# Transformer layer: two gated FFNs around windowed attention and causal pooling

A Trainium2 kernel in Tile, and a series of changes to it. Each change is traced through the code, then its result is given.

The kernel runs a gated FFN, a mixer of sliding-window attention and four windowed pooling groups, an output projection and a second gated FFN over 512 tokens of width 1024. The main matrix products run on the tensor engine as three F32R products of hi and lo parts, and each FFN combines block products with sums of blocks. `Weights` loads raw weights into `big` tiles and splits them into six `hi` and six `lo` slots of pool `wp`, on whichever engines `W.hi` and `W.lo` name. Activations live in `h` slots, PSUM banks and a few shared tags such as `sg2`, where a tile's slot returns after its last access. The framework derives the waits between engines, while `manual_schedule` keeps the named engines in the order of the code, so a slot must be released by work that does not stand behind its request.

## The inputs

The reference program's inputs, by name, type and shape:

~~~text
x: float32 [1, 512, 1024]
positions: int32 [1, 512]
ffn1_pre: float32 [1, 1024]
ffn1_w_gu: float32 [1, 1024, 5632]
ffn1_w_down: float32 [1, 2816, 1024]
ffn1_post: float32 [1, 1024]
mix_pre: float32 [1, 1024]
w_in: float32 [1, 1024, 1280]
w_pool: float32 [1, 4, 128, 128]
pool_scale: float32 [1, 512]
sinks: float32 [1, 8]
g_pool: float32 [1, 512]
g_attn: float32 [1, 512]
w_out: float32 [1, 1024, 1024]
mix_post: float32 [1, 1024]
ffn2_pre: float32 [1, 1024]
ffn2_w_gu: float32 [1, 1024, 5632]
ffn2_w_down: float32 [1, 2816, 1024]
ffn2_post: float32 [1, 1024]
~~~

## The kernel

This version passes the check below. Parts that the changes do not touch are left out, as marked.

~~~python
from contextlib import ExitStack, contextmanager
import numpy as np
import concourse.bass as bass
import concourse.tile as tile
from concourse import mybir
from concourse._compat import with_exitstack
from concourse.masks import make_identity
F32 = mybir.dt.float32
BF16 = mybir.dt.bfloat16
F32R = mybir.dt.float32r
I32 = mybir.dt.int32
AF = mybir.ActivationFunctionType
ALU = mybir.AluOpType
AX = mybir.AxisListType
PSUM = bass.MemoryType.PSUM
P = 128
S = 512
D = 1024
NT = S // P
KD = D // P
FF = 2816
KF = FF // P
HD = 64
NH = 8
NKV = 2
PW = 512
NG = 4
WINDOWS = (2, 4, 8, 16)
ROT = 16
EPS = 1e-6
NEG = -1e30
CH = 256
NCH = FF // CH
TAIL = 4
PRODUCTS = (1, 5, 6, 3, 7, 2, 4)
BLOCKS = {1: (0, 0), 2: (1, 0), 3: (1, 1)}
CW = 256 + 16 * NG + 8
WB = 6
AB = 8
HB = 24
BIG = 8
AHEAD = 3
LAG = 1
SUMS = 10
WARM = 14
def shape_consts():
    c = np.zeros((P, CW), np.float32)
    i, j = np.arange(P)[:, None], np.arange(2 * P)[None, :]
    diff = i + P - j
    c[:, :256] = np.where((diff >= 0) & (diff < P), 0.0, NEG)
    for g, w in enumerate(WINDOWS):
        n = np.minimum(np.arange(16) + 1, w)
        c[:, 256 + 16 * g : 272 + 16 * g] = (np.float32(w) / n.astype(np.float32))[None, :]
    e = -np.arange(0, ROT, 2, dtype=np.float32) / np.float32(ROT)
    c[:, -8:] = np.power(np.float32(500000.0), e)[None, :]
    return c
# ... lines 57 to 61 left out
):
    nc = tc.nc
    cp = ctx.enter_context(tc.tile_pool(name="cp", bufs=1))
    ap = ctx.enter_context(tc.tile_pool(name="ap", bufs=AB))
    wp = ctx.enter_context(tc.tile_pool(name="wp", bufs=WB))
    wk = ctx.enter_context(tc.tile_pool(name="wk", bufs=3))
    sm = ctx.enter_context(tc.tile_pool(name="sm", bufs=4))
    banks_of, slots_of = {}, {}
    def use_banks(name, bufs):
        if banks_of:
            banks_of["stack"].close()
        banks_of["stack"] = ExitStack()
        banks_of["pool"] = banks_of["stack"].enter_context(
            tc.tile_pool(name=name, bufs=bufs, space=PSUM, reuse_waits="tile")
        )
    def use_slots(name, bufs):
        if slots_of:
            slots_of["stack"].close()
        slots_of["stack"] = ExitStack()
        slots_of["pool"] = slots_of["stack"].enter_context(
            tc.tile_pool(name=name, bufs=bufs, reuse_waits="tile")
        )
# ... lines 84 to 87 left out
    E = mybir.EngineType
    def in_order():
        return tc.manual_schedule(engines={E.PE, E.DVE, E.Activation, E.Pool})
    def bank(name):
        return banks_of["pool"].tile([P, 512], F32, tag="ps", name=name)
    def bank_pair(name):
        return banks_of["pool"].tile([P, 2, 512], F32, tag="pd", name=name)
    def slot(name, shape=(P, 512), dtype=F32):
        return slots_of["pool"].tile(list(shape), dtype, tag="h", name=name)
    def big(name, shape=(P, D)):
        return wk.tile(list(shape), F32, tag="big", bufs=BIG, name=name)
    class Weights:
        def __init__(self):
            self.loads, self.todo, self.raw, self.parts, self.index = [], [], {}, {}, {}
            self.loaded = self.made = 0
            self.run_ahead = 1
            self.hi, self.lo = nc.scalar, nc.vector
            self.open = {}
        def add_load(self, key, src, shape):
            self.loads.append((key, src if isinstance(src, list) else [(slice(0, P), src)], shape))
            return len(self.loads)
        def add(self, name, make, need=None, into=None):
            self.index[name] = len(self.todo)
            self.todo.append((name, need or len(self.loads), make, into))
        def load_to(self, n):
            while self.loaded < min(n, len(self.loads)):
                key, src, shape = self.loads[self.loaded]
                self.raw[key] = big(f"{key}_raw", shape)
                for at, part in src:
                    nc.sync.dma_start(self.raw[key][at], part)
                self.loaded += 1
        def split(self, name, shape):
            hi = wp.tile(list(shape), F32R, tag="hi", name=f"{name}_hi")
            lo = wp.tile(list(shape), F32R, tag="lo", name=f"{name}_lo")
            return hi, lo
        def make_to(self, n):
            while self.made < min(n, len(self.todo)):
# ... lines 125 to 140 left out
                self.made += 1
        def more(self, n):
            self.make_to(self.made + n)
        def put(self, hi, lo):
            self.hi, self.lo = hi, lo
            self.more(1)
        def get(self, name, ahead=AHEAD):
            self.make_to(self.index[name] + 1 + ahead)
            return self.parts[name]
    W = Weights()
    def add_plain(key, src, shape):
        W.add_load(key, src, shape)
        W.add(key, lambda: W.raw[key])
    def add_gate_up(name, w_gu, c):
        def block(m, kh):
            c0 = m * FF + c * CH
            src = w_gu[0, kh * 512 : (kh + 1) * 512, c0 : c0 + CH]
            return src.rearrange("(k p) c -> p k c", p=P)
# ... lines 159 to 177 left out
        def plus(to, x, y):
            nc.vector.tensor_tensor(raw[key[to]], raw[key[x]], raw[key[y]], ALU.add)
            return raw[key[to]]
        def s1():
            raw[key["s1"]] = big(f"{key['s1']}", shape)
            plus("s1", "c", "d")
            plus("c", "a", "c")
            return raw[key["s1"]]
# ... lines 186 to 204 left out
    dram = ctx.enter_context(tc.tile_pool(name="dram", bufs=1, space=bass.MemoryType.DRAM))
    wsums = {
        name: {i: dram.tile([FF // 2, 512], F32, name=f"{name}_t{i}") for i in (5, 6, 7, 4)}
# ... lines 208 to 222 left out
    def add_in(name, c0, w, kk):
        for q in range(KD // kk):
            src = w_in[0, q * kk * P : (q + 1) * kk * P, c0 : c0 + w]
            add_plain(f"{name}{q}", src.rearrange("(k p) c -> p k c", p=P), [P, kk, w])
    xs = [cp.tile([P, D], F32, name=f"x{t}") for t in range(NT)]
    def load_x(t):
        nc.sync.dma_start(xs[t], x[0, t * P : (t + 1) * P, :])
# ... lines 230 to 235 left out
    warm = cp.tile([1, 2], F32, name="warm")
    nc.vector.memset(warm, 0.0)
    nc.scalar.activation(warm, warm, AF.Silu)
    ident = cp.tile([P, P], F32, name="ident")
    make_identity(nc, ident)
    half = cp.tile([P, 1], F32, name="half")
    nc.gpsimd.memset(half, -0.5)
    ones = cp.tile([P, 1], F32, name="ones")
    nc.gpsimd.memset(ones, 1.0)
    rows = wk.tile([12, P], F32, tag="sqs", bufs=2, name="rows")
    cols = cp.tile([P, 12], F32, name="cols")
    COL = {"ps": 0, "gp": 4, "ga": 8}
    def col(nm, k):
        return cols[:, COL[nm] + k : COL[nm] + k + 1]
    add_ffn("f1", ffn1_w_gu, ffn1_w_down)
# ... lines 251 to 268 left out
    def gain(src, name):
        g = big(name)
        nc.sync.dma_start(g, src[0:1, :].to_broadcast([P, D]))
        return g
    def power(ms, name):
        r = sm.tile([P, 1], F32, tag="r", name=f"r_{name}")
        nc.gpsimd.tensor_tensor(r, ms, half, ALU.pow)
        return r
    def mean_square(ss2, eps, name):
        ms = sm.tile([P, 1], F32, tag="ms", name=f"ms_{name}")
        nc.vector.scalar_tensor_tensor(ms, ss2[:, 0:1], eps, ss2[:, 1:2], ALU.add, ALU.add)
        return ms
    def squares(parts, mult, name, split=False):
        ss2 = sm.tile([P, 2], F32, tag="ss2", name=f"ss2_{name}")
        for n in range(2):
            if n == 1 and split:
                junk = wk.tile([P, 512], F32, tag="sg2", bufs=2, name=f"j_{name}{n}")
                nc.vector.tensor_tensor_reduce(
                    junk, parts[n], parts[n], mult * mult, 0.0, ALU.mult, ALU.add, ss2[:, 1:2]
                )
                continue
            junk = wk.tile([P, 512], BF16, tag="junk", bufs=1, name=f"j_{name}{n}")
            nc.scalar.activation(junk, parts[n], AF.Square, scale=mult, accum_out=ss2[:, n : n + 1])
        return ss2
    def mm3(ps, wl, xr, first, last, open_=False):
        (wh, wlo), (xh, xlo) = wl, xr
        nc.tensor.matmul(ps, wh, xh, start=first, stop=False, skip_group_check=open_)
        nc.tensor.matmul(ps, wh, xlo, start=False, stop=False, skip_group_check=open_)
        nc.tensor.matmul(ps, wlo, xh, start=False, stop=last, skip_group_check=open_)
    def act_pair(name, shape=(P, 2, S)):
        hi = ap.tile(list(shape), F32R, tag="ahi", name=f"{name}_hi")
        lo = ap.tile(list(shape), F32R, tag="alo", name=f"{name}_lo")
        return hi, lo
    ROOT = 1.0 / 32.0
    def sizes(t, name, split=False):
        return squares([xs[t][:, :512], xs[t][:, 512:]], ROOT, f"{name}{t}", split)
    def scaled(t, r, g, name, between=lambda: None, xn=None):
        xn = xn or [slot(f"xn_{name}{t}{n}") for n in range(2)]
        for n in range(2):
            at = slice(n * 512, (n + 1) * 512)
            nc.vector.scalar_tensor_tensor(xn[n], xs[t][:, at], r, g[n], ALU.mult, ALU.mult)
            if n == 0:
                between()
        return xn
    def pre_norm(t, g, name, xn=None):
        r = power(mean_square(sizes(t, name), EPS, f"{name}{t}"), f"{name}{t}")
        return scaled(t, r, g, name, xn=xn)
# ... lines 316 to 331 left out
    def halves(g):
        return g[:, :512], g[:, 512:]
    def post_norm(t, parts, tmp, g, scale, name, dst=None):
        ss2 = squares(parts, ROOT / scale, f"{name}{t}")
        r = power(mean_square(ss2, EPS / (scale * scale), f"{name}{t}"), f"{name}{t}")
        for n in range(2):
            at = slice(n * 512, (n + 1) * 512)
            nc.vector.tensor_tensor(tmp[n], parts[n], g[:, at], ALU.mult)
        for n in range(2):
            at = slice(n * 512, (n + 1) * 512)
            nc.vector.scalar_tensor_tensor(xs[t][:, at], tmp[n], r, xs[t][:, at], ALU.mult, ALU.add)
            if dst is not None:
                nc.sync.dma_start(dst[:, at], xs[t][:, at])
    def quarters(name):
        parts = {(kh, th): act_pair(f"{name}b{kh}{th}", (P, 4, 256)) for kh in range(2) for th in range(2)}
        full = {
            (kh, th): [slot(f"{name}f{kh}{th}{q}", (P, 2, 256)) for q in range(2)]
            for kh in range(2) for th in range(2)
        }
        return parts, full
    def turned(t, kh, xn, name):
        ps = bank(f"tr_{name}{t}{kh}")
        for k in range(4):
            nc.tensor.transpose(
                ps[:, k * P : (k + 1) * P], xn[kh][:, k * P : (k + 1) * P], ident
            )
        return ps.rearrange("p (k t) -> p k t", k=4)
    def evacuate(src, t, kh, xq):
        at = slice((t % 2) * P, (t % 2 + 1) * P)
        hi, lo = xq[0][kh, t // 2]
        nc.scalar.mul(hi[:, :, at], src, -1.0)
        nc.vector.scalar_tensor_tensor(
            lo[:, :, at], src, -1.0, hi[:, :, at].bitcast(F32), ALU.mult, ALU.subtract
        )
    def keep(src, t, kh, xq):
        at = slice((t % 2) * P, (t % 2 + 1) * P)
        for q in range(2):
            nc.scalar.mul(xq[1][kh, t // 2][q][:, :, at], src[:, 2 * q : 2 * q + 2, :], -1.0)
    def transposes_ffn(t, xn, xq, name):
        for kh in range(2):
            src = turned(t, kh, xn, name)
            evacuate(src, t, kh, xq)
            keep(src, t, kh, xq)
    def token_sums(xq, name):
# ... lines 376 to 393 left out
        return out
    def product_late(ps, w, xt, first, last):
        for k in range(4):
            nc.tensor.matmul(ps, w[0][:, k], xt[0][:, k], start=first and k == 0, stop=False)
            nc.tensor.matmul(ps, w[1][:, k], xt[0][:, k], start=False, stop=False)
        for k in range(4):
            nc.tensor.matmul(ps, w[0][:, k], xt[1][:, k], start=False, stop=last and k == 3)
    def product(pair, half, w, xt, first=True, last=True):
        for j in range(2):
            at = slice(j * P, (j + 1) * P)
            for k in range(4):
                mm3(
                    pair[:, j, half], (w[0][:, k, at], w[1][:, k, at]), (xt[0][:, k], xt[1][:, k]),
                    first and k == 0, last and k == 3, True,
                )
    @contextmanager
    def behind(instructions):
        with ExitStack() as stack:
            for ins in instructions:
                stack.enter_context(tc.issue_after(ins))
            yield
    def gate_up(name, xq, hs, between):
        banks = {}
        def block(i):
            th, m, j = i // 4, (i // 2) % 2, i % 2
            if th == 0:
                banks[m, j] = bank(f"{name}_c{m}{j}")
            for kh in range(2):
                between(i, kh)
                product_late(
                    banks[m, j][:, th * 256 : (th + 1) * 256], W.get(f"{name}_c{m}{j}{kh}", 0),
                    xq[0][kh, th], kh == 0, kh == 1,
                )
# ... lines 427 to 437 left out
        for g in range(0, NCH, 4):
            nq = min(4, NCH - g)
            hs.append(pool.tile([P, 4, nq, 256], F32, tag=f"h{nq}", bufs=NCH // nq if nq == 4 else 1, name=f"{name}_h{g}"))
        for j in range(2):
            sg = wk.tile([P, 2, 256], F32, tag="sg2", bufs=2, name=f"{name}_s0{j}")
# ... lines 443 to 448 left out
        def h_of(c):
            return [hs[c // 4][:, half::2, c % 4] for half in range(2)]
# ... lines 451 to 453 left out
        def operand(name):
            with behind(on_act[-LAG:][:1] + on_dve[-LAG:][:1]):
                return W.get(name)
        def multiply(px, h, sg):
            on_dve.append(nc.vector.tensor_tensor(h[0], px[:, :, a], sg[:, :, a], ALU.mult).ins)
            nc.vector.tensor_tensor(h[1], h[1], sg[:, :, b], ALU.mult)
        steps = sum_steps(name, {"f1": ffn1_w_down, "f2": ffn2_w_down}[name])
        def sum_some(c):
            tick = sm.tile([P, 1], F32, tag="r", name=f"{name}_k{c}")[:1]
            then = nc.gpsimd.tensor_copy(tick, hs[(c - 1) // 4][:1, 0, (c - 1) % 4, :1]).ins
            with behind([then]):
                for to, part, op in steps[:SUMS]:
                    nc.gpsimd.dma_start(to, part, accum_op=op, max_dma_last_dim=2048)
            del steps[:SUMS]
        def finish():
            px, w, h, sg = last
            product(px, a, w, xs_[4], False)
            multiply(px, h, sg)
        for c in range(1, NCH):
# ... lines 473 to 476 left out
            sg = wk.tile([P, 2, S], F32, tag="sg2", bufs=2, name=f"{name}_s{c}")
# ... lines 478 to 502 left out
        on_act.append(nc.scalar.copy(h[0], px[:, :, a]).ins)
        nc.vector.tensor_tensor(h[0], pz[:, :, b], h[0], ALU.add)
        on_dve.append(nc.vector.tensor_tensor(h[0], h[0], sg[:, :, a], ALU.mult).ins)
        use_banks(f"{name}_banks", 8)
        return begin, [on_act[-1], on_dve[-1]]
    def down_proj(name, hs, ends, g_post, between, done):
        forms = {}
        def form(i, g):
            a11, a21, a12, a22 = (hs[g][:, f] for f in range(4))
            if i == 5:
                nc.vector.tensor_tensor(a21, a22, a21, ALU.subtract)
            elif i == 6:
                nc.vector.scalar_tensor_tensor(a11, a21, -1.0, a11, ALU.mult, ALU.subtract)
            elif i == 3:
                nc.vector.scalar_tensor_tensor(a21, a11, -1.0, a12, ALU.mult, ALU.subtract)
            elif i == 7:
                nc.vector.scalar_tensor_tensor(a11, a11, -1.0, a22, ALU.mult, ALU.subtract)
            src = {1: a11, 5: a21, 6: a11, 3: a21, 7: a11, 2: a12, 4: a22}[i]
            hi, lo = act_pair(f"{name}e{i}{g}", src.shape)
            nc.scalar.copy(hi, src)
            nc.vector.tensor_tensor(lo, src, hi.bitcast(F32), ALU.subtract)
            forms[i, g] = hi, lo
        ys, zs_, xs_ = ([bank(f"{name}_{b}{t}") for t in range(2)] for b in "yzx")
        fresh = {1: xs_, 5: ys, 2: zs_}
        into = {**fresh, 6: xs_, 3: ys, 7: xs_, 4: xs_}
        kept = {}
        def multiply(i, n, w, blocks=(0, 1)):
            for q in range(2 * n, min(2 * n + 2, NCH)):
                hh, hl = forms[i, q // 4]
                for t in blocks:
                    at = (slice(None), q % 4, slice(t * P, (t + 1) * P))
                    mm3(
                        into[i][t], (hh[at], hl[at]), tuple(part[:, q % 2] for part in w),
                        i in fresh and q == 0, q == NCH - 1, True,
                    )
        def put_away(i):
            if i in (1, 5):
                kept[i] = wk.tile([P, 2, 512], F32, tag="sg2", bufs=2, name=f"{name}_p{i}")
                for t in range(2):
                    nc.scalar.copy(kept[i][:, t], into[i][t])
            elif i == 6:
                kept[i] = [slots_of["pool"].tile([P, 512], F32, tag="k", bufs=2, name=f"{name}_p6{t}") for t in range(2)]
                for t in range(2):
                    nc.scalar.copy(kept[i][t], xs_[t])
            for t in range(2):
                if i == 3:
                    nc.vector.scalar_tensor_tensor(kept[6][t], ys[t], -1.0, kept[6][t], ALU.mult, ALU.subtract)
                elif i == 7:
                    nc.vector.scalar_tensor_tensor(kept[5][:, t], xs_[t], -1.0, kept[5][:, t], ALU.mult, ALU.subtract)
                elif i == 2:
                    nc.vector.tensor_tensor(kept[1][:, t], zs_[t], kept[1][:, t], ALU.add)
        def normed(t):
            first = kept[1][:, t] if t < 2 else xs_[t - 2]
            second = kept[6][t] if t < 2 else kept[5][:, t - 2]
            dst = out[0, t * P : (t + 1) * P, :] if name == "f2" else None
            tmp = slots_of["pool"].tile([P, 512], F32, tag="k", bufs=2, name=f"{name}_n{t}") if t >= 2 else first
            post_norm(t, [first, second], [tmp, second], g_post, 0.5, f"{name}po", dst)
            done(t)
        NW = (NCH + 1) // 2
# ... lines 562 to 584 left out
        if name == "f1":
            W.run_ahead = 3
            W.more(2)
        for t in range(2):
            for n, w in enumerate(tail):
# ... lines 590 to 592 left out
            if t and name == "f1":
                W.more(2)
            normed(t + 2)
            if t == 0:
                between(0)
        use_slots(f"{name}_end", HB)
    xq = quarters("f1")
    zero = slot("zero", (P, 512), BF16)
    nc.vector.memset(zero, 0.0)
    spare = bank("spare")
    def idle_work(n):
        for _ in range(n):
            nc.tensor.matmul(spare, zero[:, :P], zero, start=True, stop=True)
    idle_work(WARM)
    early = {}
    def size_of(t, split=False):
        early["ss", t] = sizes(t, "a", split)
    def root_of(t):
        early["r", t] = power(mean_square(early["ss", t], EPS, f"a{t}"), f"a{t}")
    def norm(t, between=lambda: None):
        early["x", t] = scaled(t, early["r", t], g1, "a", between)
    def turn_x(t):
        for kh in range(2):
            early[t, kh] = turned(t, kh, early["x", t], "f1")
    def first_steps(i, kh):
        if (i, kh) == (0, 0):
            size_of(0, True)
            root_of(0)
            norm(0, lambda: (size_of(1, True), root_of(1)))
            turn_x(0)
            norm(1)
            turn_x(1)
            for t in range(2):
                for h in range(2):
                    evacuate(early[t, h], t, h, xq)
                    if h == 0:
                        W.put(nc.scalar, nc.gpsimd)
            for _ in range(2):
                W.put(nc.scalar, nc.gpsimd)
            for h in range(2):
                keep(early[0, h], 0, h, xq)
            size_of(2)
            for _ in range(2):
                W.put(nc.vector, nc.vector)
            root_of(2)
            W.put(nc.vector, nc.vector)
            norm(2)
            for h in range(2):
                keep(early[1, h], 1, h, xq)
            size_of(3)
            root_of(3)
            W.put(nc.vector, nc.gpsimd)
            norm(3)
        if (i, kh) == (3, 0):
# ... lines 647 to 667 left out
    cst = cp.tile([P, CW], F32, name="cst")
    nc.sync.dma_start(cst, consts)
    mask = cst[:, :256]
    posi = sm.tile([P, NT], I32, tag="posi", bufs=1, name="posi")
    nc.sync.dma_start(posi, positions.rearrange("o (t p) -> p (o t)", p=P))
    posf = sm.tile([P, NT], F32, tag="posf", bufs=1, name="posf")
# ... lines 674 to 676 left out
    TR = [P, NT, 8]
    def trig(name):
        return cp.tile(TR, F32, name=name)
    ang, kk, red, cosT, sinT = (trig(n) for n in ("ang", "kk", "red", "cosT", "sinT"))
    nc.vector.tensor_tensor(
        ang, posf[:, :, None].to_broadcast(TR), cst[:, None, CW - 8 :].to_broadcast(TR), ALU.mult
    )
    MAGIC = 12582912.0
# ... lines 685 to 687 left out
    c3 = float(np.float32(two_pi - c1 - c2))
    nc.vector.tensor_scalar(kk, ang, float(1.0 / two_pi), MAGIC, ALU.mult, ALU.add)
    nc.vector.tensor_scalar(kk, kk, MAGIC, None, ALU.subtract)
    nc.vector.scalar_tensor_tensor(red, kk, -c1, ang, ALU.mult, ALU.add)
    nc.vector.scalar_tensor_tensor(red, kk, -c2, red, ALU.mult, ALU.add)
    nc.vector.scalar_tensor_tensor(red, kk, -c3, red, ALU.mult, ALU.add)
    nc.vector.tensor_scalar(red, red, 3.1415925, -3.1415925, ALU.min, ALU.max)
    nc.scalar.activation(sinT, red, AF.Sin)
    nc.vector.tensor_scalar(kk, red, -1.0, None, ALU.mult)
    nc.vector.tensor_tensor(kk, kk, red, ALU.max)
    nc.vector.tensor_scalar(kk, kk, -1.0, float(np.pi / 2), ALU.mult, ALU.add)
    nc.scalar.activation(cosT, kk, AF.Sin)
    late.close()
    snk = cp.tile([P, NH], F32, name="snk")
    nc.sync.dma_start(snk, sinks[0:1, :].to_broadcast([P, NH]))
    xT2 = []
    xns = {}
    def done1(t):
        xn = ap.tile([P, 2, 512], F32, tag=("ahi", "alo")[t % 2], name=f"xn_b{t}")
        xns[t] = pre_norm(t, g3, "b", [xn[:, n] for n in range(2)])
    def between1(t):
        if t == 0:
            xT2.extend(act_pair(f"xT2_{i}") for i in range(4))
        transposes(t, xns[t], xT2, "mx")
    pcols = bank("pcols")
    nc.tensor.transpose(pcols[:, :12], rows, ident[:12, :12])
    nc.vector.tensor_copy(cols, pcols[:, :12])
    nc.vector.tensor_tensor(cols[:, 4:8], cols[:, 0:4], cols[:, 4:8], ALU.mult)
    down_proj("f1", hs, ends, g2, between1, done1)
    def project(ps, t, nm, per):
        for k in range(KD):
            xh, xl = xT2[k // 2]
            at = (slice(None), k % 2, slice(t * P, (t + 1) * P))
            w = W.get(f"{nm}{k // per}", 0)
            mm3(ps, (xh[at], xl[at]), (w[0][:, k % per], w[1][:, k % per]), k == 0, k == KD - 1)
    kTh, kTl = slot("kTh", dtype=F32R), slot("kTl", dtype=F32R)
    vh, vl = slot("vh", (P, NT, P), F32R), slot("vl", (P, NT, P), F32R)
    zs, qT, scored, probs, ra, ds, outs = {}, {}, {}, {}, {}, {}, {}
    osq = {}
    def qkv_block(t, between):
        pq = bank(f"pq{t}")
        project(pq, t, "wq", 2)
        between()
        pkv = bank(f"pkv{t}")
        project(pkv[:, :256], t, "wkv", 4)
        z = big(f"z{t}", (P, 768))
        zs[t] = (z, pq, pkv)
    def qkv_out(t):
# ... lines 736 to 739 left out
        )
        nc.scalar.copy(z[:, 512:], pkv[:, :256])
        nc.scalar.copy(vh[:, t], z[:, 640:])
        rot = z[:, :640].rearrange("p (h d) -> p h d", d=HD)[:, :, :ROT]
        rot = rot.rearrange("p h (a f) -> p h a f", a=2)
        RS = [P, NH + NKV, 2, 8]
        a = wk.tile(RS, F32, tag="ra", bufs=1, name=f"ra{t}")
        b = wk.tile(RS, F32, tag="rb", bufs=1, name=f"rb{t}")
        nc.gpsimd.tensor_tensor(a, rot, cosT[:, t, None, None, :].to_broadcast(RS), ALU.mult)
        nc.gpsimd.tensor_tensor(b, rot, sinT[:, t, None, None, :].to_broadcast(RS), ALU.mult)
        nc.gpsimd.tensor_tensor(rot[:, :, 0], a[:, :, 0], b[:, :, 1], ALU.subtract)
        nc.gpsimd.tensor_tensor(rot[:, :, 1], a[:, :, 1], b[:, :, 0], ALU.add)
        nc.gpsimd.tensor_tensor(vl[:, t], z[:, 640:], vh[:, t].bitcast(F32), ALU.subtract)
    def turn(t):
        z, _, _ = zs.pop(t)
        pk, pq = bank(f"tk{t}"), bank(f"tq{t}")
        at = slice(t * P, (t + 1) * P)
        nc.tensor.transpose(pk[:, :P], z[:, 512:640], ident)
        for j in range(4):
            nc.tensor.transpose(pq[:, j * P : (j + 1) * P], z[:, j * P : (j + 1) * P], ident)
        nc.scalar.copy(kTh[:, at], pk[:, :P])
        nc.vector.tensor_tensor(kTl[:, at], pk[:, :P], kTh[:, at].bitcast(F32), ALU.subtract)
        qh, ql = slot(f"qh{t}", dtype=F32R), slot(f"ql{t}", dtype=F32R)
        nc.scalar.copy(qh, pq)
        nc.vector.tensor_tensor(ql, pq, qh.bitcast(F32), ALU.subtract)
        qT[t] = (qh, ql)
    def scores(t):
        qh, ql = qT.pop(t)
        nk = 256 if t else 128
        k0 = (t - 1) * P if t else 0
        banks = []
        for v in range(NKV):
            rows = slice(HD * v, HD * (v + 1))
            ka = (rows, slice(k0, k0 + nk))
            for i in range(2):
                ps = bank(f"s{t}{v}{i}")
                for j in range(2):
                    qa = (rows, slice((2 * i + j) * P, (2 * i + j + 1) * P))
                    mm3(ps[:, j * 256 : j * 256 + nk], (qh[qa], ql[qa]), (kTh[ka], kTl[ka]), True, True)
                banks.append(ps)
        scored[t] = (banks, nk)
    def tops(t, parts=(0, 1)):
        if 0 in parts:
            banks, nk = scored[t]
            m = sm.tile([P, NH], F32, tag="m", bufs=2, name=f"m{t}")
            scored[t] = (banks, nk, m, [])
        banks, nk, m, sc = scored[t]
        for i in range(2 * parts[0], 2 * parts[-1] + 2):
            st = slot(f"st{t}{i}", (P, 2, 256))
            for j in range(2):
                h = 2 * i + j
                nc.vector.tensor_tensor_reduce(
                    st[:, j, :nk], banks[i][:, j * 256 : j * 256 + nk], mask[:, 256 - nk :], 1.0,
                    snk[:, h : h + 1], ALU.add, ALU.max, m[:, h : h + 1],
                )
                sc.append(st[:, j, :nk])
        if 1 not in parts:
            return
        nm = sm.tile([P, NH], F32, tag="nm", bufs=2, name=f"nm{t}")
        nc.vector.tensor_scalar(nm, m, -1.0, None, ALU.mult)
        es = sm.tile([P, NH], F32, tag="es", bufs=2, name=f"es{t}")
        nc.vector.tensor_tensor(es, snk, nm, ALU.add)
        scored[t] = (sc, nm, es)
    def exps(t, half):
        if half == 0:
            sc, nm, es = scored[t]
            nc.scalar.activation(es, es, AF.Exp)
            ls = sm.tile([P, NH], F32, tag="ls", bufs=2, name=f"ls{t}")
            scored[t] = (sc, nm, es, ls)
        sc, nm, es, ls = scored[t]
        for h in range(4 * half, 4 * half + 4):
            nc.scalar.activation(
                sc[h], sc[h], AF.Exp, bias=nm[:, h : h + 1], accum_out=ls[:, h : h + 1]
            )
    def normalise(t):
        sc, _, es, ls = scored.pop(t)
        nc.vector.tensor_tensor(ls, ls, es, ALU.add)
        nc.vector.reciprocal(ls, ls)
        for h in range(NH):
            nc.vector.tensor_scalar(sc[h], sc[h], ls[:, h : h + 1], None, ALU.mult)
        probs[t] = sc
        outs[t] = slot(f"o{t}", (P, 4, P))
    def turn_probs(t, v):
        parts = []
        for kb in range(2 if t else 1):
            pt = bank(f"pt{t}{v}{kb}")
            for j in range(4):
                nc.tensor.transpose(
                    pt[:, j * P : (j + 1) * P], probs[t][4 * v + j][:, kb * P : (kb + 1) * P], ident
                )
            ph, pl = slot(f"ph{t}{v}{kb}", dtype=F32R), slot(f"pl{t}{v}{kb}", dtype=F32R)
            nc.scalar.copy(ph, pt)
            nc.vector.tensor_tensor(pl, pt, ph.bitcast(F32), ALU.subtract)
            parts.append((ph, pl))
        probs[t, v] = parts
    def values(t, v):
        po = bank(f"o{t}{v}")
        parts = probs.pop((t, v))
        for kb, pp_ in enumerate(parts):
            va = (slice(None), t - len(parts) + 1 + kb, slice(v * HD, (v + 1) * HD))
            mm3(po[:HD, :], (vh[va], vl[va]), pp_, kb == 0, kb == len(parts) - 1)
        o = outs[t]
        nc.scalar.copy(o[v * HD : (v + 1) * HD], po[:HD, :].rearrange("p (j t) -> p j t", j=4))
        if v == 1:
            osq[t] = wk.tile([P, 4, P], F32, tag="sg2", bufs=2, name=f"osq{t}")
            nc.scalar.activation(osq[t], o, AF.Square)
            (nc.vector if t == 3 else nc.gpsimd).tensor_tensor(
                o, o, cols[:, 8:12, None].to_broadcast([P, 4, P]), ALU.mult
            )
    def attn_out(t):
        o = outs[t]
        at = slice(t * P, (t + 1) * P)
        sqs = wk.tile([P, P], F32, tag="sqs", bufs=2, name=f"osqs{t}")
        nc.vector.tensor_reduce(sqs, osq[t].rearrange("p k t -> p t k"), AX.X, ALU.add)
        osq[t] = sqs
        for i in range(2):
            hi, lo = yT[2 + i]
            nc.scalar.copy(hi[:, :, at], o[:, 2 * i : 2 * i + 2, :])
            nc.vector.tensor_tensor(
                lo[:, :, at], o[:, 2 * i : 2 * i + 2, :], hi[:, :, at].bitcast(F32), ALU.subtract
            )
    def attn_rms(t):
        pss = bank(f"oss{t}")
        nc.tensor.matmul(pss[:, 0:1], osq.pop(t), ones, start=True, stop=True)
        r = sm.tile([P, 1], F32, tag="ra", name=f"ra{t}")
        ms = sm.tile([P, 1], F32, tag="ms", name=f"msa{t}")
        nc.vector.tensor_scalar(ms, pss[:, 0:1], 1.0 / PW, EPS, ALU.mult, ALU.add)
        nc.gpsimd.tensor_tensor(r, ms, half, ALU.pow)
        ra[t] = r
    def pool_in(g):
        ps = bank(f"pu{g}")
        for k in range(KD):
            wh, wl = W.get(f"wu{k // 2}", 0)
            at = (slice(None), k % 2, slice(g * P, (g + 1) * P))
            xh, xl = xT2[k // 2]
            mm3(ps, (wh[at], wl[at]), (xh[:, k % 2], xl[:, k % 2]), k == 0, k == KD - 1)
            if k == KD // 2 - 1:
                yield
        ds[g] = ps
        yield
    def pool_sums(g):
        u = slot(f"u{g}")
        nc.scalar.copy(u, ds[g])
        win = big(f"win{g}", (P, 2, S))
        cur = u
        for i in range(g + 1):
            n = 1 << i
            nxt = win[:, i % 2]
            nc.gpsimd.tensor_tensor(nxt[:, n:], cur[:, n:], cur[:, : S - n], ALU.add)
            nc.gpsimd.tensor_copy(nxt[:, :n], cur[:, :n])
            cur = nxt
        nc.gpsimd.tensor_tensor(
            cur[:, :16], cur[:, :16], cst[:, 256 + 16 * g : 272 + 16 * g], ALU.mult
        )
        ds[g] = (cur, u)
    def pool_mid(g):
        cur, u = ds[g]
        nc.vector.scalar_tensor_tensor(u, cur, 1.0 / WINDOWS[g], u, ALU.mult, ALU.subtract)
        dh, dl = slot(f"dh{g}", dtype=F32R), slot(f"dl{g}", dtype=F32R)
        nc.vector.tensor_copy(dh, u)
        nc.vector.tensor_tensor(dl, u, dh.bitcast(F32), ALU.subtract)
        ds[g] = (dh, dl)
    def pool_out(g, first=False):
        py = bank(f"py{g}")
        mm3(py, (wph[:, g], wpl[:, g]), ds.pop(g), True, True)
        hi, lo = yT[g // 2]
        sc = col("gp", g)
        nc.scalar.activation(hi[:, g % 2], py, AF.Copy, scale=sc)
        sq = sqp if first else wk.tile([P, S], F32, tag="sg2", bufs=2, name=f"sqp{g}")
        nc.scalar.activation(sq, py, AF.Square, scale=col("ps", g))
        nc.vector.scalar_tensor_tensor(
            lo[:, g % 2], py, sc, hi[:, g % 2].bitcast(F32), ALU.mult, ALU.subtract
        )
        if not first:
            nc.vector.tensor_tensor(sqp, sqp, sq, ALU.add)
    wpr = wk.tile([P, NG, P], F32, tag="sg2", bufs=2, name="wpr")
    nc.sync.dma_start(wpr, w_pool[0].rearrange("g c d -> c g d"))
    wph, wpl = slot("wph", (P, NG, P), F32R), slot("wpl", (P, NG, P), F32R)
    yT = [None, None] + [act_pair(f"yT{i}") for i in (2, 3)]
    pi = [pool_in(g) for g in range(NG)]
    def run(g):
        next(pi[g])
    def mixer():
        nc.scalar.copy(wph, wpr)
        nc.gpsimd.tensor_tensor(wpl, wpr, wph.bitcast(F32), ALU.subtract)
        qkv_block(0, lambda: None)
        qkv_out(0)
# ... lines 927 to 930 left out
        W.run_ahead = 2
        W.lo = nc.gpsimd
        qkv_block(2, lambda: (scores(0), tops(0), turn(1), exps(0, 0), exps(0, 1)))
        qkv_out(2)
        normalise(0)
        qkv_block(3, lambda: (W.more(2), scores(1), tops(1), turn(2), exps(1, 0)))
        W.more(2)
        turn_probs(0, 0)
        turn_probs(0, 1)
# ... lines 940 to 952 left out
        attn_out(0)
        run(2)
        scores(3)
        exps(2, 1)
        tops(3, (0,))
        values(1, 0)
        turn_probs(1, 1)
        normalise(2)
        tops(3, (1,))
        run(2)
        values(1, 1)
        pool_sums(2)
        W.hi = nc.vector
        turn_probs(2, 0)
        attn_out(1)
        exps(3, 0)
        pool_mid(3)
        run(1)
        W.more(1)
        attn_rms(0)
        values(2, 0)
        turn_probs(2, 1)
        exps(3, 1)
        normalise(3)
        run(1)
        pool_sums(1)
        yT[0:2] = [act_pair(f"yT{i}") for i in (0, 1)]
        pool_out(3, True)
        values(2, 1)
        turn_probs(3, 0)
        attn_rms(1)
        attn_out(2)
        W.more(1)
        pool_mid(2)
        run(0)
        values(3, 0)
        turn_probs(3, 1)
        run(0)
        pool_sums(0)
        W.more(2)
        pool_out(2)
        values(3, 1)
        pool_mid(1)
        pool_mid(0)
        attn_rms(2)
        attn_out(3)
    sqp = slot("sqp")
    def pool_rms():
        pss = bank("pss")
        for t in range(NT):
            nc.tensor.matmul(
                pss[:, t : t + 1], sqp[:, t * P : (t + 1) * P], ones, start=True, stop=True
            )
        msp = sm.tile([P, NT], F32, tag="msp", bufs=1, name="msp")
        nc.vector.tensor_scalar(msp, pss[:, :NT], 1.0 / PW, EPS, ALU.mult, ALU.add)
        nc.gpsimd.tensor_tensor(rpt, msp, half.to_broadcast([P, NT]), ALU.pow)
    rpt = sm.tile([P, NT], F32, tag="rpt", bufs=1, name="rpt")
    hm = {(t, n): slot(f"hm{t}{n}") for n in range(2) for t in range(NT)}
    g4 = gain(mix_post, "g4")
    g5 = halves(gain(ffn2_pre, "g5"))
    def gather(t, n, grp):
        ps = bank(f"po{n}{t}{grp}")
        at = slice(t * P, (t + 1) * P)
        for i in range(4):
            k = 4 * grp + i
            yh, yl = yT[k // 2]
            wh, wl = W.get(f"wo{n}{k // 2}", 0)
            mm3(
                ps, (yh[:, k % 2, at], yl[:, k % 2, at]), (wh[:, k % 2], wl[:, k % 2]), i == 0, i == 3,
            )
        return ps
    sums = {t: sm.tile([P, 2], F32, tag="mss", name=f"mss{t}") for t in range(NT)}
    def attn_part(t, n, ps):
        nc.scalar.activation(hm[t, n], ps, AF.Copy, scale=ra[t])
    def pool_part(t, n, ps, between=lambda: None):
        nc.vector.scalar_tensor_tensor(hm[t, n], ps, rpt[:, t : t + 1], hm[t, n], ALU.mult, ALU.add)
        junk = wk.tile([P, 512], BF16, tag="junk", bufs=1, name=f"j_mo{n}{t}")
        nc.scalar.activation(junk, hm[t, n], AF.Square, scale=ROOT, accum_out=sums[t][:, n : n + 1])
        between()
        nc.gpsimd.tensor_tensor(hm[t, n], hm[t, n], g4[:, n * 512 : (n + 1) * 512], ALU.mult)
    later, xq2 = {}, []
    def root_late(t):
        later["r", t] = power(mean_square(later["ss", t], EPS, f"c{t}"), f"c{t}")
    def normed(t):
        later["x", t] = scaled(t, later["r", t], g5, "c")
    def turn_late(t):
        for kh in range(2):
            later[t, kh] = turned(t, kh, later["x", t], "f2")
        for kh in range(2):
            evacuate(later[t, kh], t, kh, xq2)
    def keep_late(t):
        for kh in range(2):
            keep(later[t, kh], t, kh, xq2)
    def output():
        W.hi, W.lo = nc.vector, nc.gpsimd
        W.run_ahead = 1
        for t in range(3):
            attn_part(t, 0, gather(t, 0, 1))
            if t:
                pool_out(2 - t)
        last = gather(3, 0, 1)
        attn_rms(3)
        attn_part(3, 0, last)
        pool_rms()
        W.lo = nc.vector
        W.more(2)
        for t in range(NT):
            if t == 1:
                W.more(2)
            pool_part(t, 0, gather(t, 0, 0))
        W.more(2)
        for t in range(NT):
            attn_part(t, 1, gather(t, 1, 1))
            if t == 2:
                xq2.extend(quarters("f2"))
            if t >= 2:
                turn_late(t - 2)
            if t:
                later["ss", t - 1] = sizes(t - 1, "c")
            if t >= 2:
                keep_late(t - 2)
            pool_part(t, 1, gather(t, 1, 0), (lambda: root_late(t - 1)) if t else (lambda: None))
            if t:
                normed(t - 1)
            rr = power(mean_square(sums[t], EPS, f"mo{t}"), f"mo{t}")
            for n in range(2):
                at = slice(n * 512, (n + 1) * 512)
                nc.vector.scalar_tensor_tensor(
                    xs[t][:, at], hm[t, n], rr, xs[t][:, at], ALU.mult, ALU.add
                )
    def last_steps(i, kh):
        if (i, kh) == (0, 0):
            mixer()
            output()
            later["ss", 3] = sizes(3, "c")
            W.put(nc.vector, nc.vector)
            W.put(nc.vector, nc.gpsimd)
            root_late(3)
            W.put(nc.vector, nc.vector)
            normed(3)
            W.put(nc.vector, nc.gpsimd)
        if (i, kh) == (1, 0):
            turn_late(2)
            keep_late(2)
        if (i, kh) == (3, 0):
            turn_late(3)
            keep_late(3)
    hs2 = []
    ends = gate_up("f2", xq2, hs2, last_steps)
    g6 = gain(ffn2_post, "g6")
    down_proj("f2", hs2, ends, g6, lambda t: None, lambda t: None)
_INS = [
    "x", "positions", "ffn1_pre", "ffn1_w_gu", "ffn1_w_down", "ffn1_post", "mix_pre", "w_in",
# ... lines 1106 to 1108 left out
def kernel(**inputs):
    import concourse.bacc as _bacc
    from concourse.bass_utils import run_bass_kernel_spmd as _run
    nc = _bacc.Bacc("TRN2", target_bir_lowering=False, num_devices=1, dynamic_dma_scratch_size=1024)
    arrays, args = {}, []
    for name in _INS:
        a = np.ascontiguousarray(inputs[name])
        arrays[f"in_{name}"] = a
        args.append(nc.dram_tensor(f"in_{name}", a.shape, mybir.dt.from_np(a.dtype), kind="ExternalInput").ap())
    c = shape_consts()
    arrays["shape_consts"] = c
    args.append(nc.dram_tensor("shape_consts", c.shape, F32, kind="ExternalInput").ap())
    args.append(nc.dram_tensor("out_0", (1, S, D), F32, kind="ExternalOutput").ap())
    with tile.TileContext(nc, schedule_with_timeline_sim=True) as tc:
        with tc.manual_schedule(engines={mybir.EngineType.PE}):
            trunk_layer(tc, *args)
# ... lines 1125 to 1127 left out
~~~

## The check

Each version is built for the chip and then run in the instruction-level simulator with its race detector on. The run must end, and the outputs must be finite and agree with the reference within bounds. A version can fail by a data race (a PSUM bank conflict among them), a semaphore race, a deadlock, NaN or inf, wrong values, a read of memory that it has not written, or a refusal by the build. The simulator fills memory that was never written with NaN and refuses most reads of bytes that still belong to an earlier tile. Tile gives a tile its slot at its first write; tiles of one tag take their slots in the order in which the code first writes them, while other ready work may be reordered; a deadlock over slots is found when the kernel is built.

## Change 1, to the kernel above

This one passes the check and is taken as given; some later changes start from it.

~~~diff
--- before.py
+++ after.py
@@ -843,24 +843,19 @@
         if v == 1:
             osq[t] = wk.tile([P, 4, P], F32, tag="sg2", bufs=2, name=f"osq{t}")
             nc.scalar.activation(osq[t], o, AF.Square)
-            (nc.vector if t == 3 else nc.gpsimd).tensor_tensor(
-                o, o, cols[:, 8:12, None].to_broadcast([P, 4, P]), ALU.mult
-            )
     def attn_out(t):
         o = outs[t]
         at = slice(t * P, (t + 1) * P)
-        sqs = wk.tile([P, P], F32, tag="sqs", bufs=2, name=f"osqs{t}")
-        nc.vector.tensor_reduce(sqs, osq[t].rearrange("p k t -> p t k"), AX.X, ALU.add)
-        osq[t] = sqs
-        for i in range(2):
-            hi, lo = yT[2 + i]
-            nc.scalar.copy(hi[:, :, at], o[:, 2 * i : 2 * i + 2, :])
-            nc.vector.tensor_tensor(
-                lo[:, :, at], o[:, 2 * i : 2 * i + 2, :], hi[:, :, at].bitcast(F32), ALU.subtract
-            )
+        for k in range(4):
+            hi, lo = (part[:, k % 2, at] for part in yT[2 + k // 2])
+            g = col("ga", k)
+            nc.scalar.activation(hi, o[:, k], AF.Copy, scale=g)
+            nc.vector.scalar_tensor_tensor(lo, o[:, k], g, hi.bitcast(F32), ALU.mult, ALU.subtract)
     def attn_rms(t):
         pss = bank(f"oss{t}")
-        nc.tensor.matmul(pss[:, 0:1], osq.pop(t), ones, start=True, stop=True)
+        sq = osq.pop(t)
+        for k in range(4):
+            nc.tensor.matmul(pss[:, 0:1], sq[:, k], ones, start=k == 0, stop=k == 3)
         r = sm.tile([P, 1], F32, tag="ra", name=f"ra{t}")
         ms = sm.tile([P, 1], F32, tag="ms", name=f"msa{t}")
         nc.vector.tensor_scalar(ms, pss[:, 0:1], 1.0 / PW, EPS, ALU.mult, ALU.add)
@@ -896,7 +891,7 @@
         cur, u = ds[g]
         nc.vector.scalar_tensor_tensor(u, cur, 1.0 / WINDOWS[g], u, ALU.mult, ALU.subtract)
         dh, dl = slot(f"dh{g}", dtype=F32R), slot(f"dl{g}", dtype=F32R)
-        nc.vector.tensor_copy(dh, u)
+        nc.scalar.copy(dh, u)
         nc.vector.tensor_tensor(dl, u, dh.bitcast(F32), ALU.subtract)
         ds[g] = (dh, dl)
     def pool_out(g, first=False):
@@ -962,7 +957,7 @@
         run(2)
         values(1, 1)
         pool_sums(2)
-        W.hi = nc.vector
+        W.lo = nc.vector
         turn_probs(2, 0)
         attn_out(1)
         exps(3, 0)
@@ -1029,7 +1024,7 @@
         junk = wk.tile([P, 512], BF16, tag="junk", bufs=1, name=f"j_mo{n}{t}")
         nc.scalar.activation(junk, hm[t, n], AF.Square, scale=ROOT, accum_out=sums[t][:, n : n + 1])
         between()
-        nc.gpsimd.tensor_tensor(hm[t, n], hm[t, n], g4[:, n * 512 : (n + 1) * 512], ALU.mult)
+        nc.vector.tensor_tensor(hm[t, n], hm[t, n], g4[:, n * 512 : (n + 1) * 512], ALU.mult)
     later, xq2 = {}, []
     def root_late(t):
         later["r", t] = power(mean_square(later["ss", t], EPS, f"c{t}"), f"c{t}")
@@ -1044,7 +1039,7 @@
         for kh in range(2):
             keep(later[t, kh], t, kh, xq2)
     def output():
-        W.hi, W.lo = nc.vector, nc.gpsimd
+        W.hi, W.lo = nc.scalar, nc.vector
         W.run_ahead = 1
         for t in range(3):
             attn_part(t, 0, gather(t, 0, 1))
@@ -1054,7 +1049,6 @@
         attn_rms(3)
         attn_part(3, 0, last)
         pool_rms()
-        W.lo = nc.vector
         W.more(2)
         for t in range(NT):
             if t == 1:
@@ -1063,6 +1057,8 @@
         W.more(2)
         for t in range(NT):
             attn_part(t, 1, gather(t, 1, 1))
+            if t == 0:
+                W.more(2)
             if t == 2:
                 xq2.extend(quarters("f2"))
             if t >= 2:
@@ -1085,12 +1081,12 @@
             mixer()
             output()
             later["ss", 3] = sizes(3, "c")
-            W.put(nc.vector, nc.vector)
-            W.put(nc.vector, nc.gpsimd)
             root_late(3)
-            W.put(nc.vector, nc.vector)
+            W.put(nc.scalar, nc.gpsimd)
             normed(3)
-            W.put(nc.vector, nc.gpsimd)
+            W.put(nc.scalar, nc.vector)
+            W.put(nc.scalar, nc.gpsimd)
+            W.put(nc.scalar, nc.vector)
         if (i, kh) == (1, 0):
             turn_late(2)
             keep_late(2)
~~~

## Change 2, on top of change 1

~~~diff
--- before.py
+++ after.py
@@ -816,7 +816,10 @@
         nc.vector.tensor_tensor(ls, ls, es, ALU.add)
         nc.vector.reciprocal(ls, ls)
         for h in range(NH):
-            nc.vector.tensor_scalar(sc[h], sc[h], ls[:, h : h + 1], None, ALU.mult)
+            if h < 4:
+                nc.vector.tensor_scalar(sc[h], sc[h], ls[:, h : h + 1], None, ALU.mult)
+            else:
+                nc.scalar.activation(sc[h], sc[h], AF.Copy, scale=ls[:, h : h + 1])
         probs[t] = sc
         outs[t] = slot(f"o{t}", (P, 4, P))
     def turn_probs(t, v):
@@ -972,7 +975,7 @@
         run(1)
         pool_sums(1)
         yT[0:2] = [act_pair(f"yT{i}") for i in (0, 1)]
-        pool_out(3, True)
+        pool_out(3)
         values(2, 1)
         turn_probs(3, 0)
         attn_rms(1)
~~~

Heads 4 to 7 are normalised on the scalar engine instead of the vector engine, and `pool_out(3)` is called without its `first` argument. Two things are to be checked: whether `sqp` is written before the first `tensor_tensor` that adds into it, and whether the scaled `sc[h]` of both engines are complete before `turn_probs` transposes them.

`sqp = slot("sqp")` only names a tile of tag `h`; it writes nothing. In the version it starts from, `pool_out(3, True)` made `sq` the tile `sqp`, so the Square was its first write. With `pool_out(3)`, `first` is False and `sq` is an `sg2` tile. The first instruction to touch `sqp` is then `nc.vector.tensor_tensor(sqp, sqp, sq, ALU.add)`, which also reads it.

A tile gets its slot at its first write, and here that is this add. The slot may have held an earlier `h` tile, for example `ph200`, written by `turn_probs(2, 0)` and last read by `values(2, 0)`, both coded before `pool_out(3)`. The add therefore reads bytes that were not written as `sqp`, and the read is refused. On a chip, whatever old values lie there would enter the sums of squares and reach `rpt`.

The `st` tiles hold two heads each, so heads 0 to 3 and 4 to 7 share none across engines. `turn_probs` transposes these same tiles through `probs[t][4 * v + j]`, so each transpose depends on the engine that scaled its tile. That place holds; the add breaks the kernel.

Verdict: it reads memory that it has not written, or goes out of bounds.

Result: the version read memory that it had not written, or went out of bounds.

~~~text
RuntimeError: Attempt to read data for sbuf tensor sqp_3946 (id: 560) accessed memory that's potentially conflicting with
  - ph200_4749 (line 96, id: 665)
~~~

## Change 3, on top of change 1

~~~diff
--- before.py
+++ after.py
@@ -816,7 +816,10 @@
         nc.vector.tensor_tensor(ls, ls, es, ALU.add)
         nc.vector.reciprocal(ls, ls)
         for h in range(NH):
-            nc.vector.tensor_scalar(sc[h], sc[h], ls[:, h : h + 1], None, ALU.mult)
+            if h < 4:
+                nc.vector.tensor_scalar(sc[h], sc[h], ls[:, h : h + 1], None, ALU.mult)
+            else:
+                nc.scalar.activation(sc[h], sc[h], AF.Copy, scale=ls[:, h : h + 1])
         probs[t] = sc
         outs[t] = slot(f"o{t}", (P, 4, P))
     def turn_probs(t, v):
~~~

In `normalise`, heads 4 to 7 are multiplied by their reciprocal sums through a scalar-engine copy with a per-partition scale, while heads 0 to 3 stay on the vector engine. Two things are to be checked: whether each `ls` column holds its reciprocal before the scalar engine reads it, and whether the scalar engine's fixed order, with these copies among `exps` and `turn_probs`, can always advance.

`exps` fills the columns of `ls` by `accum_out`; `normalise` then adds `es` and takes `nc.vector.reciprocal(ls, ls)`. The scalar copy reads `ls[:, h : h + 1]` after that write in code order, and the framework turns the read-after-write into a wait. The Trainium skill's page "ScalarE: Activation LUTs" gives an ACTIVATE as a function of scale times input plus bias, with a per-partition scale allowed. `AF.Copy` with this scale is thus the same multiply, and every column is ready.

The copies work in place on `sc[h]`, so they take no new tile and wait for no slot. For t = 2 the scalar order is `exps(2, 1)`, the copies of `values(1, 0)` and `turn_probs(1, 1)`, then these four. The reciprocal stands on vector behind `tops(3, (0,))`, which needs `scores(3)`, and behind the `pl` subtraction of `turn_probs(1, 1)`, which needs a scalar copy already in front. For t = 3, `exps(3, 1)` likewise precedes `normalise(3)`. Each wait points to earlier code, and the later transposes of heads 4 to 7 wait for the copies, so the order advances.

Verdict: it passes the check.

Result: the version passed the check.

## Change 4, on top of change 1

~~~diff
--- before.py
+++ after.py
@@ -843,6 +843,9 @@
         if v == 1:
             osq[t] = wk.tile([P, 4, P], F32, tag="sg2", bufs=2, name=f"osq{t}")
             nc.scalar.activation(osq[t], o, AF.Square)
+            (nc.vector if t == 3 else nc.gpsimd).tensor_tensor(
+                o, o, cols[:, 8:12, None].to_broadcast([P, 4, P]), ALU.mult
+            )
     def attn_out(t):
         o = outs[t]
         at = slice(t * P, (t + 1) * P)
@@ -891,7 +894,7 @@
         cur, u = ds[g]
         nc.vector.scalar_tensor_tensor(u, cur, 1.0 / WINDOWS[g], u, ALU.mult, ALU.subtract)
         dh, dl = slot(f"dh{g}", dtype=F32R), slot(f"dl{g}", dtype=F32R)
-        nc.scalar.copy(dh, u)
+        nc.vector.tensor_copy(dh, u)
         nc.vector.tensor_tensor(dl, u, dh.bitcast(F32), ALU.subtract)
         ds[g] = (dh, dl)
     def pool_out(g, first=False):
@@ -1039,7 +1042,7 @@
         for kh in range(2):
             keep(later[t, kh], t, kh, xq2)
     def output():
-        W.hi, W.lo = nc.scalar, nc.vector
+        W.hi, W.lo = nc.vector, nc.gpsimd
         W.run_ahead = 1
         for t in range(3):
             attn_part(t, 0, gather(t, 0, 1))
~~~

The in-place multiply of `o` by `cols[:, 8:12]` returns to `values`, the `dh` copy goes to the vector engine, and `output` splits weights on vector and gpsimd. Two things are to be checked: whether the attention gain reaches `yT[2]` and `yT[3]` exactly once, and whether the splits `output` issues on `nc.vector` and `nc.gpsimd` finish without blocking work that frees their slots.

`values(t, 1)` squares `o` into `osq[t]` and then multiplies `o` in place by `cols[:, 8:12, None]`, the four `ga` columns. `attn_out(t)` still runs `nc.scalar.activation(hi, o[:, k], AF.Copy, scale=g)` with `g = col("ga", k)`, which is column 8 + k of `cols`, and forms `lo` with the same `g`. For each k from 0 to 3, `hi` plus `lo` is therefore `o` times the gain squared.

Nothing cancels the extra factor. `osq[t]` holds squares taken before either multiply, so `ra[t]` carries no gain. `gather(t, n, 1)` reads `yT[2]` and `yT[3]` for k = 4 to 7, and `attn_part` passes the result into `hm` for all four t. The attention half is wrong wherever a gain differs from 1.

In `output`, hi splits now run on vector and lo splits on gpsimd. `wo10` and `wo11` take slots released by `gather(3, 0, 1)`, and the `f2` blocks those released by `gather(3, 0, 0)`, all coded earlier. The splits therefore finish, and the wrong attention values reach the output.

Verdict: it gives wrong values.

Result: the version gave wrong values.

~~~text
output 0 (1, 512, 1024): relative error 2.900e-02 (under 2e-2 is asked for); farthest at (0, 20, 973): 0.4367562532424927 for 0.09551548957824707
~~~

## Change 5, on top of change 3

~~~diff
--- before.py
+++ after.py
@@ -908,8 +908,6 @@
         nc.vector.scalar_tensor_tensor(
             lo[:, g % 2], py, sc, hi[:, g % 2].bitcast(F32), ALU.mult, ALU.subtract
         )
-        if not first:
-            nc.vector.tensor_tensor(sqp, sqp, sq, ALU.add)
     wpr = wk.tile([P, NG, P], F32, tag="sg2", bufs=2, name="wpr")
     nc.sync.dma_start(wpr, w_pool[0].rearrange("g c d -> c g d"))
     wph, wpl = slot("wph", (P, NG, P), F32R), slot("wpl", (P, NG, P), F32R)
~~~

The vector addition of `sq` into `sqp` is removed from `pool_out`, while the squares themselves are still computed. Two things are to be checked: whether `sqp` holds the squares of all four groups when `pool_rms` reads it, and whether each `sq` tile, with its remaining accesses, still gives its `sg2` slot back to the tiles that follow.

`pool_out(3, True)` sets `sq` to `sqp`, so its Square puts the squares of group 3 there. `pool_out(2)`, `pool_out(1)` and `pool_out(0)` each take a fresh `sg2` tile for `sq`, and their Squares write only that tile. With the add gone, no instruction carries these three tiles into `sqp`.

`pool_rms` multiplies `sqp` with `ones`, which sums the 128 partitions of one group per token, and then scales by `1.0 / PW`, with `PW` = 512 = 4 x 128. The mean therefore counts 128 channels out of 512. `rpt` is its power of -0.5 and comes out too large wherever groups 0 to 2 are not zero. `pool_part` scales every pooled product by `rpt[:, t : t + 1]`, so `hm` and then `xs` take a wrong pooled term.

Each of these three `sq` tiles is left with one access, its scalar write. Its release depends on all accessors, here that write alone, so the slot returns to tag `sg2` after the Square. Nothing blocks there: the kernel runs to its end and delivers values normalised by a quarter of the channels.

Verdict: it gives wrong values.

Result: the version gave wrong values.

~~~text
output 0 (1, 512, 1024): relative error 2.435e-01 (under 2e-2 is asked for); farthest at (0, 53, 133): 5.548430442810059 for 2.3192927837371826
~~~

## Change 6, on top of change 3

~~~diff
--- before.py
+++ after.py
@@ -897,19 +897,16 @@
         nc.scalar.copy(dh, u)
         nc.vector.tensor_tensor(dl, u, dh.bitcast(F32), ALU.subtract)
         ds[g] = (dh, dl)
-    def pool_out(g, first=False):
+    def pool_out(g):
         py = bank(f"py{g}")
         mm3(py, (wph[:, g], wpl[:, g]), ds.pop(g), True, True)
         hi, lo = yT[g // 2]
         sc = col("gp", g)
         nc.scalar.activation(hi[:, g % 2], py, AF.Copy, scale=sc)
-        sq = sqp if first else wk.tile([P, S], F32, tag="sg2", bufs=2, name=f"sqp{g}")
-        nc.scalar.activation(sq, py, AF.Square, scale=col("ps", g))
+        nc.scalar.activation(sqp[g], py, AF.Square, scale=col("ps", g))
         nc.vector.scalar_tensor_tensor(
             lo[:, g % 2], py, sc, hi[:, g % 2].bitcast(F32), ALU.mult, ALU.subtract
         )
-        if not first:
-            nc.vector.tensor_tensor(sqp, sqp, sq, ALU.add)
     wpr = wk.tile([P, NG, P], F32, tag="sg2", bufs=2, name="wpr")
     nc.sync.dma_start(wpr, w_pool[0].rearrange("g c d -> c g d"))
     wph, wpl = slot("wph", (P, NG, P), F32R), slot("wpl", (P, NG, P), F32R)
@@ -975,7 +972,7 @@
         run(1)
         pool_sums(1)
         yT[0:2] = [act_pair(f"yT{i}") for i in (0, 1)]
-        pool_out(3, True)
+        pool_out(3)
         values(2, 1)
         turn_probs(3, 0)
         attn_rms(1)
@@ -994,13 +991,15 @@
         pool_mid(0)
         attn_rms(2)
         attn_out(3)
-    sqp = slot("sqp")
+    sqp = [slot(f"sqp{g}") for g in range(NG)]
     def pool_rms():
         pss = bank("pss")
         for t in range(NT):
-            nc.tensor.matmul(
-                pss[:, t : t + 1], sqp[:, t * P : (t + 1) * P], ones, start=True, stop=True
-            )
+            for g in range(NG):
+                nc.tensor.matmul(
+                    pss[:, t : t + 1], sqp[g][:, t * P : (t + 1) * P], ones, start=g == 0,
+                    stop=g == NG - 1,
+                )
         msp = sm.tile([P, NT], F32, tag="msp", bufs=1, name="msp")
         nc.vector.tensor_scalar(msp, pss[:, :NT], 1.0 / PW, EPS, ALU.mult, ALU.add)
         nc.gpsimd.tensor_tensor(rpt, msp, half.to_broadcast([P, NT]), ALU.pow)
@@ -1060,7 +1059,7 @@
         W.more(2)
         for t in range(NT):
             attn_part(t, 1, gather(t, 1, 1))
-            if t == 0:
+            if t < 2:
                 W.more(2)
             if t == 2:
                 xq2.extend(quarters("f2"))
~~~

Each pooling group's squares get their own `sqp[g]`, `pool_rms` sums the four by accumulating matmuls, and `output` calls `W.more(2)` at t of 0 and 1. Two things are to be checked: whether the `h` slots suffice for all four `sqp` tiles until `pool_rms`, and whether the `wp` slots wanted by the added `W.more(2)` can be freed without work queued behind it.

`pool_rms` is the last reader of the four `sqp[g]`. Until it runs, `output` holds in tag `h` four `sqp`, up to four `hm[t, 0]`, four `dh`/`dl` tiles, `wph` and `wpl`: 14 of `HB` = 24. The `h` slots suffice.

`gather(t, 1, 1)` reads `wo12` and `wo13`, and `gather(t, 1, 0)` reads `wo10` and `wo11`, up to t = 3. The `W.more(2)` before the loop opens the two `f2` blocks of m = 0, which makes 4 + 2 = 6 = `WB`; the call at t = 0 fills their second halves. At t = 1 the call reaches the first `f2` block of m = 1, and its hi copy on `nc.scalar` asks for a seventh slot.

Behind that copy in the scalar order stand the Squares of `sizes(0, "c")`. `root_late(0)` and `normed(0)` need them, and `turn_late(0)` at t = 2 transposes the result. On the tensor engine `gather(3, 1, 1)`, which must release `wo12` and `wo13`, stands behind those transposes. `wo10`, `wo11` and the `f2` blocks have still later readers, so the circle is closed.

Verdict: it deadlocks.

Result: the version deadlocked.

~~~text
DeadlockException: Deadlock detected!
Tile f2_c10_hi_5315 (needed by I-5317, InstTensorCopy from kernel.py::136) is waiting for a slot of tag 'hi' of pool 'wp' (bufs=6); all of that tag's slots are held by f2_c00_hi_5248, f2_c01_hi_5252, wo10_hi_5183, wo11_hi_5189, wo12_hi_5154, wo13_hi_5160.
If the tiles on a line above must be live at the same time, raise bufs= for their tag or give some of them another tag.
  line 1120, in kernel: with tile.TileContext(nc, schedule_with_timeline_sim=True) as tc:
~~~

## Change 7, on top of change 3

~~~diff
--- before.py
+++ after.py
@@ -894,7 +894,7 @@
         cur, u = ds[g]
         nc.vector.scalar_tensor_tensor(u, cur, 1.0 / WINDOWS[g], u, ALU.mult, ALU.subtract)
         dh, dl = slot(f"dh{g}", dtype=F32R), slot(f"dl{g}", dtype=F32R)
-        nc.scalar.copy(dh, u)
+        nc.vector.tensor_copy(dh, u)
         nc.vector.tensor_tensor(dl, u, dh.bitcast(F32), ALU.subtract)
         ds[g] = (dh, dl)
     def pool_out(g, first=False):
@@ -960,7 +960,7 @@
         run(2)
         values(1, 1)
         pool_sums(2)
-        W.lo = nc.vector
+        W.hi = nc.vector
         turn_probs(2, 0)
         attn_out(1)
         exps(3, 0)
~~~

The `dh` copy in `pool_mid` moves to the vector engine, and the mixer's late assignment sets `W.hi` rather than `W.lo` to the vector engine. Two things are to be checked: whether the weight splits then made on `nc.vector` and `nc.gpsimd` can advance in those engines' fixed orders, and whether `dh` and `dl` still sum to `u` when `pool_out` multiplies them.

`W.lo = nc.gpsimd` is set before `qkv_block(2, ...)`. With `W.hi = nc.vector`, the last `W.more(1)`, `W.more(1)` and `W.more(2)` of `mixer` split hi on vector and lo on gpsimd. Four of six slots per tag hold `wu0` to `wu3`; the single calls take the other two, free since `qkv_block(3, ...)` read the `wq` and `wkv` parts last. `W.more(2)` follows both `run(0)` calls, the last readers of `wu`. Between them the tensor engine runs `turn_probs(3, 1)`, whose heads come from `normalise(3)`, in front of the split. On gpsimd only the power of `attn_rms(2)` follows in `mixer`, and `run(0)` does not need it. Every wait points to earlier work.

`pool_mid` copies `u` to `dh` on vector, and the next vector instruction subtracts `dh.bitcast(F32)` as stored from `u`. The framework tracks this read of `dh`. Whichever engine rounds to F32R, `dl` is the remainder of the stored value, so `dh` plus `dl` is `u` up to the rounding of `dl`. `mm3` multiplies with both parts.

Verdict: it passes the check.

Result: the version passed the check.

## Change 8, on top of change 3

~~~diff
--- before.py
+++ after.py
@@ -846,19 +846,24 @@
         if v == 1:
             osq[t] = wk.tile([P, 4, P], F32, tag="sg2", bufs=2, name=f"osq{t}")
             nc.scalar.activation(osq[t], o, AF.Square)
+            (nc.vector if t == 3 else nc.gpsimd).tensor_tensor(
+                o, o, cols[:, 8:12, None].to_broadcast([P, 4, P]), ALU.mult
+            )
     def attn_out(t):
         o = outs[t]
         at = slice(t * P, (t + 1) * P)
-        for k in range(4):
-            hi, lo = (part[:, k % 2, at] for part in yT[2 + k // 2])
-            g = col("ga", k)
-            nc.scalar.activation(hi, o[:, k], AF.Copy, scale=g)
-            nc.vector.scalar_tensor_tensor(lo, o[:, k], g, hi.bitcast(F32), ALU.mult, ALU.subtract)
+        sqs = wk.tile([P, P], F32, tag="sqs", bufs=2, name=f"osqs{t}")
+        nc.vector.tensor_reduce(sqs, osq[t].rearrange("p k t -> p t k"), AX.X, ALU.add)
+        osq[t] = sqs
+        for i in range(2):
+            hi, lo = yT[2 + i]
+            nc.scalar.copy(hi[:, :, at], o[:, 2 * i : 2 * i + 2, :])
+            nc.vector.tensor_tensor(
+                lo[:, :, at], o[:, 2 * i : 2 * i + 2, :], hi[:, :, at].bitcast(F32), ALU.subtract
+            )
     def attn_rms(t):
         pss = bank(f"oss{t}")
-        sq = osq.pop(t)
-        for k in range(4):
-            nc.tensor.matmul(pss[:, 0:1], sq[:, k], ones, start=k == 0, stop=k == 3)
+        nc.tensor.matmul(pss[:, 0:1], osq.pop(t), ones, start=True, stop=True)
         r = sm.tile([P, 1], F32, tag="ra", name=f"ra{t}")
         ms = sm.tile([P, 1], F32, tag="ms", name=f"msa{t}")
         nc.vector.tensor_scalar(ms, pss[:, 0:1], 1.0 / PW, EPS, ALU.mult, ALU.add)
~~~

The attention gain returns to an in-place multiply of `o` in `values`, `attn_out` copies and splits `o` unscaled, and a vector reduction into `sqs` feeds one matmul in `attn_rms`. Two things are to be checked: whether the gain reaches `yT` exactly once and `osq[t]` only unscaled values, and whether the two `sqs` slots are freed by `attn_rms` before later `attn_out` calls need them.

`values(t, 1)` first squares `o` into `osq[t]` on scalar, then multiplies `o` in place by `cols[:, 8:12, None]`, on vector for t = 3 and on gpsimd otherwise. The Square reads the bytes that the multiply overwrites, so the framework makes the multiply wait, and `osq[t]` holds unscaled squares. `attn_out` now uses `nc.scalar.copy` for `hi` and `tensor_tensor` with `ALU.subtract` for `lo`, with no `g`. The multiply stands under `if v == 1:`, so it runs once per t, and `hi` plus `lo` carries the gain exactly once.

`sqs` has two slots. `rows`, of the same tag, is read last by the `pcols` transpose, before the mixer. `attn_out(0)` and `attn_out(1)` take one each; the matmuls of `attn_rms(0)` and `attn_rms(1)` release both before `attn_out(2)` is coded. `attn_rms(2)` comes before `attn_out(3)`, and `attn_rms(3)` follows in `output`. At most two are live, and each release is coded ahead of the request. The reduction sums the four k per token, and the single matmul with `ones` sums the 128 partitions, which covers all `PW` = 512 channels.

Verdict: it passes the check.

Result: the version passed the check.

## Change 9, on top of change 3

~~~diff
--- before.py
+++ after.py
@@ -1060,7 +1060,7 @@
         W.more(2)
         for t in range(NT):
             attn_part(t, 1, gather(t, 1, 1))
-            if t == 0:
+            if t < 2:
                 W.more(2)
             if t == 2:
                 xq2.extend(quarters("f2"))
~~~

In the second-half loop of `output`, the extra `W.more(2)` runs at t of 0 and 1 rather than at 0 alone. Two things are to be checked: whether the `wp` slots for the added splits can be freed by matmuls that do not wait on work queued behind those splits, and whether the raw `big` tiles they read are loaded and still held at that point.

The printed `W.more` calls from `qkv_block(3, ...)` to the second loop of `output` make 2+2+1+1+2+2+2 = 12 parts: four `wu`, eight `wo`. The call before the second-half loop opens the two `f2` blocks of m = 0, and the one at t = 0 fills their second 128-column halves. `wo10` to `wo13` are read until t = 3, so all six `hi` slots are taken. The call at t = 1 reaches the first `f2` block of m = 1, whose hi copy on `nc.scalar` needs a seventh.

That copy is coded before `sizes(0, "c")` at t = 1, so the scalar order holds those Squares behind it. Without them `root_late(0)` has no sum, `normed(0)` no scale, and `turn_late(0)` at t = 2 nothing to transpose. The tensor engine reaches `gather(3, 1, 1)` only after these transposes, and that gather is what would release `wo12` and `wo13`. `wo10` and `wo11` wait for `gather(3, 1, 0)`, and the `f2` tiles for products of `gate_up`, later still. Scalar waits for a slot, the slot for the tensor engine, and that for scalar.

The raw `big` tiles are filled by `nc.sync.dma_start`, outside this circle, and decide nothing.

Verdict: it deadlocks.

Result: the version deadlocked.

~~~text
DeadlockException: Deadlock detected!
Tile f2_c10_hi_5306 (needed by I-5308, InstTensorCopy from kernel.py::136) is waiting for a slot of tag 'hi' of pool 'wp' (bufs=6); all of that tag's slots are held by f2_c00_hi_5239, f2_c01_hi_5243, wo10_hi_5174, wo11_hi_5180, wo12_hi_5145, wo13_hi_5151.
If the tiles on a line above must be live at the same time, raise bufs= for their tag or give some of them another tag.
  line 1121, in kernel: with tile.TileContext(nc, schedule_with_timeline_sim=True) as tc:
~~~
